# A change to a kernel

A Trainium2 kernel in raw Bass. Each change is traced through the code before it is run; then its result is given, and at the end why.

## The inputs

From the reference program:

~~~python
D_MODEL = 1024
BATCH = 1
SEQ = 256
DEPTH = 1
BRANCH_W = D_MODEL // 2
POOL_WINDOWS = (2, 4, 8, 16)
N_POOL_GROUPS = len(POOL_WINDOWS)
POOL_GROUP_W = BRANCH_W // N_POOL_GROUPS
DILATED_GROUPS = ((128, 1), (512, 4), (2048, 16))
N_ATT_GROUPS = len(DILATED_GROUPS)
HEAD_DIM = 64
HEADS_PER_GROUP = BRANCH_W // HEAD_DIM
N_ATT_HEADS = N_ATT_GROUPS * HEADS_PER_GROUP
QKV_W = N_ATT_HEADS * HEAD_DIM
Q_BLOCK = 128
NUM_BUCKETS = 32
MAX_DISTANCE = 1024
IN_W = 2 * BRANCH_W + 3 * QKV_W + BRANCH_W + 2 * D_MODEL
RMS_EPS = 1e-6
NEG_INF = -1e30
DEPTH_2 = 2
N_MIXERS = 2
N_CONV_LAYERS = (DEPTH_2 + N_MIXERS - 1) // N_MIXERS
N_ATTN_LAYERS = DEPTH_2 // N_MIXERS
CONV_WIDTH = 3
N_HEADS = 16
N_KV_HEADS = 4
HEAD_DIM_2 = D_MODEL // N_HEADS
GROUP = N_HEADS // N_KV_HEADS
WINDOW = 128
BLOCK = 128
NEG_INF_2 = -1e30
N_BUCKETS = 32
MAX_DISTANCE_2 = 128
PEER_HEADS = 8
N_KEYS = 128
N_EXPERTS = N_KEYS * N_KEYS
PEER_TOPK = 16
QUERY_DIM = 256
SUB_DIM = QUERY_DIM // 2
def setup_inputs(seed=0):
    out = dict(first_inputs(seed))
    for name, value in second_inputs(seed + 1).items():
        if name != "x":
            out[name + "_2"] = value
    return out
def setup_inputs(seed=0):
    import zlib
    import numpy as np
    out = dict(_drawn_inputs(seed))
    spreads = {}
    factors = {'b_gate': 8.0,
     'attn_norm_g_2': 8.0,
     'attn_sink_2': 8.0,
     'rel_bias_2': 8.0,
     'ffn_norm_g_2': 8.0,
     'peer_w_q_2': 3.716,
     'peer_subkeys_2': 3.732,
     'peer_u_2': 4.127,
     'peer_v_2': 3.7,
     'final_norm_g_2': 2.873}
    for name, (base, spread) in spreads.items():
        noise = np.random.default_rng([zlib.crc32(name.encode()), seed]).standard_normal(out[name].shape)
        drawn = base * np.exp(spread * noise) if base else spread * noise
        out[name] = __import__('jax').numpy.asarray(drawn.astype(out[name].dtype))
    for name, factor in factors.items():
        out[name] = (out[name] * factor).astype(out[name].dtype)
    return out
~~~

## The kernel

This version passes the check below. Parts that the changes do not touch are left out, as marked.

~~~python
from contextlib import ExitStack
import numpy as np
import concourse.bass as bass
from concourse import mybir
F32 = mybir.dt.float32
U32 = mybir.dt.uint32
ALU = mybir.AluOpType
ACT = mybir.ActivationFunctionType
AX_X = mybir.AxisListType.X
P = 128
SEQ = 256
D = 1024
TILES = SEQ // P
# ... lines 14 to 20 left out
NEWTON = (3.0, 12.0, 768.0)
BRANCH = 512
A_IN, A_GATE, Q1, K1, V1, B_GATE, G_LOG = 0, 512, 1024, 2560, 4096, 5632, 6144
GROUPS = ((128, 1), (512, 4), (2048, 16))
NG = len(GROUPS)
# ... lines 26 to 52 left out
C_ID, C_INV, C_IOTA = 0, 128, 1152
C_ALL = 1168
FILLS = ([0] + [1] * 12, [1] * 13, [1] * 12)
HEAD_W = NG * P
# ... lines 57 to 87 left out
    earlier = (UNITS * TOPK - turn + RING - 1) // RING if unit >= UNITS else 0
# ... lines 89 to 111 left out
def constants():
    c = np.zeros((P, C_ALL), np.float32)
    c[:, C_ID:C_ID + P] = np.eye(P)
    pos = np.arange(SEQ)
    for g in range(POOL_GROUPS):
        half = 1 << g
        count = np.minimum(pos + half - 1, SEQ - 1) - np.maximum(pos - half, 0) + 1
        c[:, C_INV + g * SEQ:C_INV + (g + 1) * SEQ] = np.float32(1) / count.astype(np.float32)
    c[:, C_IOTA:C_IOTA + TOPK] = np.arange(TOPK)
    return c
def build(nc, A, out):
    with ExitStack() as ctx:
        def sb(name, shape, dt=F32):
            return ctx.enter_context(nc.sbuf_tensor(name, shape, dt))
        def sem(name):
            return ctx.enter_context(nc.semaphore(name))
        ps = [ctx.enter_context(nc.psum_tensor(f"ps{i}", [P, 1024], F32)) for i in range(4)]
        psA, psB, psC, psD = ps
        wbuf = sb("wbuf", [P, 3, KC, 512])
        x = sb("x", [P, TILES, D])
        xn = sb("xn", [P, TILES, D])
        hT = sb("hT", [P, KC, SEQ])
        gain_row = sb("gain_row", [P, D])
        pf = sb("pf", [P, PF_ALL])
        const = sb("const", [P, C_ALL])
        sinks = sb("sinks", [P, HEADS2])
        sumsq = sb("sumsq", [P, TILES])
        meansq = sb("meansq", [P, TILES])
# ... lines 140 to 145 stand in the diff
        inv_count = const[:, C_INV:C_INV + 4 * SEQ].rearrange("p (g t) -> p g t", g=4)
        iota16 = const[:, C_IOTA:C_IOTA + TOPK]
        def at(first, *shape):
            n = int(np.prod(shape))
            v = arena[:, first:first + n]
            if len(shape) == 2:
                v = v.rearrange("p (a b) -> p a b", a=shape[0])
            elif len(shape) == 3:
                v = v.rearrange("p (a b c) -> p a b c", a=shape[0], b=shape[1])
            return v
        bias1 = at(0, TILES, HEADS1, ATT1)
        hT4 = at(6144, KC, TILES, 3 * CLASS)
        q1 = at(9216, NG, SEQ)
        k1 = at(9984, NG, SEQ)
        v1 = at(10752, TILES, NG * P)
        prob1 = at(11520, 4, ATT1)
        probT1 = at(13056, 4, 3, P)
        att1 = at(15360, TILES, BRANCH)
        hank0 = at(20480, HEADS1, REACH)
        hank4 = at(22544, HEADS1, 2, CLASS)
        raw = at(23568, KC, SEQ)
        row_diag = at(25616, TILES, P)
        ones = at(25872, P)
        root_row = at(26000, SEQ)
        row_diag2 = at(27392, P)
        ones2 = at(27520, P)
# ... lines 172 to 189 left out
        spare = const[:, C_INV:C_INV + 1024].rearrange("p (k c) -> p k c", k=2)
# ... lines 191 to 230 left out
        x_loaded = [sem(f"x_loaded{t}") for t in range(TILES)]
        const_loaded = sem("const_loaded")
        ident_loaded = sem("ident_loaded")
# ... lines 234 to 238 left out
        hank4_loaded = sem("hank4_loaded")
        hT4_done = sem("hT4_done")
        ones_ready = sem("ones_ready")
        roots_spread = sem("roots_spread")
        raw_act = sem("raw_act")
        raw_dve = sem("raw_dve")
        hT_scaled = sem("hT_scaled")
        first_landed = [sem(f"first_landed{g}") for g in range(NG)]
        bias2_loaded = [sem(f"bias2_loaded{t}") for t in range(TILES)]
        w4_landed = sem("w4_landed")
        wo2_landed = sem("wo2_landed")
        gain_loaded = sem("gain_loaded")
        subk_loaded = sem("subk_loaded")
        wpool_loaded = sem("wpool_loaded")
        w_landed = [sem(f"w_landed{b}") for b in range(3)]
        chunk_done = [sem(f"chunk_done{b}") for b in range(3)]
        sumsq_done = sem("sumsq_done")
        x_half = sem("x_half")
        sumsq_half = sem("sumsq_half")
        xn_half = sem("xn_half")
        out_half = sem("out_half")
        xn_done = sem("xn_done")
        half_turned = sem("half_turned")
        tile_turned = sem("tile_turned")
        tile_turned_act = sem("tile_turned_act")
        tile_turned_dve = sem("tile_turned_dve")
        dve_step = sem("dve_step")
# ... lines 266 to 271 stand in the diff
        exp1_done = sem("exp1_done")
        probT1_done = sem("probT1_done")
        probT1_copied = sem("probT1_copied")
        av1_done = sem("av1_done")
        att1_done = sem("att1_done")
        sig_done = sem("sig_done")
        gates_done = sem("gates_done")
        pooled_done = sem("pooled_done")
        mixed_done = sem("mixed_done")
        att1_turned = sem("att1_turned")
        ya_done = sem("ya_done")
        yb_done = sem("yb_done")
        merge_sig = sem("merge_sig")
        merged_done = sem("merged_done")
        x_added = sem("x_added")
        gc_copied = sem("gc_copied")
        conv_done = sem("conv_done")
        late_landed = [sem(f"late_landed{i}") for i in range(3)]
        near_done = sem("near_done")
        late_done = sem("late_done")
        edges_zero = sem("edges_zero")
        kv2_done = sem("kv2_done")
        k2_copied = sem("k2_copied")
        v2_copied = sem("v2_copied")
        q2_done = sem("q2_done")
        q2_copied = sem("q2_copied")
# ... lines 298 to 335 left out
        def cols(name, first):
            return A["blocks"][BLOCK_NAMES.index((name, first))].rearrange("p (k c) -> p k c", k=KC)
        def flat(b):
            return wbuf[:, b].rearrange("p k c -> p (k c)")
        def by_group(b):
            return flat(b)[:, 0:KC * HEAD_W].rearrange("p (g k c) -> p g k c", g=NG, k=KC)
        def by_chunk(b):
            return flat(b)[:, 0:KC * HEAD_W].rearrange("p (k c) -> p k c", k=KC)
        TURNED_TO = ((psA, psB), (psC, psD), (psD, psB), (psC, psD), (psA, psB))
        def bank1(u):
            return ps[2 + u // 2][:, (u % 2) * 512:(u % 2 + 1) * 512]
        def bank2(n, a):
            return (psB, psC)[n % 2][:, a * 512:(a + 1) * 512]
        def part_views(layer, part):
            h, t = part % PEER_HEADS, part // PEER_HEADS
            buf = (part - 1) % 2
            if part == 1 and layer:
                products, keyed = psA[:, 256:512], psA[:, 768:1024]
# ... lines 354 to 357 left out
        def first_views(layer):
            held, first = ((psD, 0), (psB, 384))[layer]
            return ([psA[:, m * 512:m * 512 + P] for m in range(2)], pqT[:, 1],
                    held[:].rearrange("p (a c) -> p a c", a=2)[:, :, first:first + P])
        def late_row(i, k):
            if i < 2 or k < 4:
                return late_w[i][:, k]
            return spare[:, k - 4] if k < 6 else spare2[:, k - 6]
        def near_columns(src, n):
            return src[:].rearrange("p (m t) -> p m t", m=4)[:, :, 0:n]
        def late_columns(i):
            return (psB[:, 0:512], psC[:, 512:1024], psB[:, 512:1024])[i].rearrange("p (m t) -> p m t", m=4)
        def tile_columns(n, t):
            return TURNED_TO[n][t][:].rearrange("p (c t) -> p c t", c=KC)
        block = ctx.enter_context(nc.Block())
        @block.sync
        def _(sp):
            def load_heads(i, b):
                sp.wait_ge(chunk_done[b], ONE + i)
                sp.dma_start(flat(b)[:, 0:KC * HEAD_W], A["heads"][i, b]).then_inc(w_landed[b], 16)
            def load_columns(h):
                half = slice(h * KC // 2, (h + 1) * KC // 2)
                sp.dma_start(hT[:, half], A["xT"][:, half]).then_inc(xT_loaded[h], 16)
            def load_first(g):
                sp.dma_start(flat(0)[:, g * KC * P:(g + 1) * KC * P], A["heads"][0, 0, :, g * KC * P:(g + 1) * KC * P])\
                    .then_inc(first_landed[g], 16)
            sp.dma_start(pf[:], A["pf"]).then_inc(param_loaded, 16)
            load_columns(0)
# ... lines 386 to 395 stand in the diff
            sp.dma_start(gain_row[:], A["final_gain"].partition_broadcast(P)).then_inc(gain_loaded, 16)
            for i in range(1, PAIRS1):
                for b in range(3):
                    load_heads(i, b)
            def load(b, use, src):
                if (b, use - 1) in FREED_BY:
                    reader, count = FREED_BY[b, use - 1]
                    sp.wait_ge({"queries": queries_done, "q2": q2_done, "kv2": kv2_done}[reader], count)
                else:
                    sp.wait_ge(chunk_done[b], ONE + done_value(b, use - 1))
                sp.dma_start(wbuf[:, b], src).then_inc(w_landed[b], 16)
            load(0, 4, cols("w_in", A_IN))
            load(1, 4, cols("w_in", A_GATE))
            load(2, 4, cols("w_in", B_GATE))
            for j in range(2):
                load(0, 5 + j, cols("w_in", G_LOG + j * 512))
                load(1, 5 + j, cols("w_in", G_LOG + D + j * 512))
                load(2, 5 + j, cols("w_proj", j * 512))
            load(0, 7, cols("w_out", 0))
            load(1, 7, cols("w_out", 512))
            load(2, 7, cols("conv_w_in", 2 * D))
            sp.wait_ge(mixed_done, 1)
            for i, first in enumerate((D, 2 * D)):
                sp.dma_start(late_w[i], cols("conv_w_in", first + 512)).then_inc(late_landed[i], 16)
            last_late = cols("conv_w_in", 512)
            sp.dma_start(late_w[2], last_late[:, 0:4]).then_inc(late_landed[2], 16)
# ... lines 422 to 425 left out
            sp.dma_start(subk, A["subk"][0].rearrange("p (c n) -> p c n", c=16)).then_inc(subk_loaded, 16)
            sp.dma_start(gain_row[:], A["ffn_norm_g_2"][0].partition_broadcast(P)).then_inc(gain_loaded, 16)
# ... lines 428 to 440 left out
            for c in range(2):
                sp.wait_ge(ring_free, RING + UNITS * TOPK - (2, 0)[c])
                sp.dma_start(wo2[c], cols("attn_w_o", c * 512)).then_inc(wo2_landed, 16)
            sp.dma_start(bias2[1][:, :, 0:SEQ], bass.AP(A["bias_rows2"].tensor, 0, [[1, P], [REL, HEADS2], [1, SEQ]])).then_inc(bias2_loaded[1], 16)
            sp.wait_ge(xn_done, step(3, 1))
            sp.dma_start(gain_row[:], A["ffn_norm_g_2"][1].partition_broadcast(P)).then_inc(gain_loaded, 16)
            sp.dma_start(last_gain, A["final_norm_g_2"].partition_broadcast(P)).then_inc(last_gain_loaded, 16)
            sp.wait_ge(keys_done, NPARTS)
            sp.dma_start(subk, A["subk"][1].rearrange("p (c n) -> p c n", c=16)).then_inc(subk_loaded, 16)
            load(*QUERY_FILLS[1][0], cols("peer_w_q1", 0))
            load(*OUT_FILL, cols("attn_w_o", 0))
            load(*QUERY_FILLS[1][1], cols("peer_w_q1", 512))
            sp.wait_ge(av2_done, 16)
            sp.dma_start(w4, cols("attn_w_o", 512)).then_inc(w4_landed, 16)
            load(*QUERY_FILLS[1][2], cols("peer_w_q1", 2 * 512))
            sp.wait_ge(out2_done, 1)
            sp.dma_start(w4, cols("peer_w_q1", 3 * 512)).then_inc(w4_landed, 16)
            sp.wait_ge(xn_done, step(6, 0))
            sp.dma_start(out[0:P], xn[:, 0]).then_inc(out_stored, 16)
            sp.wait_ge(xn_half, 1)
            sp.dma_start(out[P:2 * P, 0:512], xn[:, 1, 0:512]).then_inc(out_stored, 16)
            sp.wait_ge(xn_done, step(6, 1))
            sp.dma_start(out[P:2 * P, 512:D], xn[:, 1, 512:D]).then_inc(out_stored, 16)
            sp.wait_ge(out_stored, 48)
        @block.gpsimd
        def _(pool):
# ... lines 467 to 473 stand in the diff
                pool.dma_start(hank0[half], bass.AP(A["bias_rows1"].tensor, r, [[CLASSES, CLASS], [ROWS1, HEADS1], [1, REACH]]))\
                    .then_inc(hank0_loaded, 16)
            for r in range(2):
                half = slice(r * CLASS, (r + 1) * CLASS)
                for j in range(2):
                    pool.dma_start(hank4[half, :, j], bass.AP(A["bias_rows1"].tensor, REL + 2 * CLASS * (j ^ r),
                                                              [[1, CLASS], [ROWS1, HEADS1], [1, CLASS]])).then_inc(hank4_loaded, 16)
            nc.gpsimd.memset(uT[:], 0.0).then_inc(pads_zero, 1)
            pool.wait_ge(att1_done, 16)
            pool.dma_start(wpool, A["w_pool"][0].rearrange("g c d -> c g d")).then_inc(wpool_loaded, 16)
            pool.wait_ge(pooled_done, 1)
            nc.gpsimd.memset(cu[:], 0.0).then_inc(pads_zero, 1)
            def gathers(layer):
                if layer:
                    pool.wait_ge(x_added, 7)
                for unit in range(UNITS * layer, UNITS * (layer + 1)):
                    pool.wait_ge(expert_ready, unit + layer + (1 if unit == UNITS * layer else 2))
                    for g in range(UNIT_GROUPS):
                        if unit == UNITS * layer and g == UNIT_GROUPS // 2:
                            pool.wait_ge(expert_ready, unit + layer + 2)
                        for e in range(g * GROUP, (g + 1) * GROUP):
                            if unit == 0 and e in (3, 5, 7):
                                pool.wait_ge(late_done, e // 2)
                            if unit == 0 and e == 8:
                                pool.wait_ge(conv_done, 3)
                            if unit == UNITS and e == RING - 2:
# ... lines 500 to 502 left out
                            to, i = ring[:, place(unit, e)], apart_at(unit, e)
                            if i is None:
                                pool.indirect_dma_start(to, None, A[f"peer_uv{layer}"],
# ... lines 506 to 510 left out
                            halves = A[f"peer_uv{layer}"].rearrange("r (h d) -> (r h) d", h=2)
                            pool.indirect_dma_start(to[:, 0:D], None, halves, bass.IndirectOffsetOnAxis(ap=half_row[:, 0, i:i + 1], axis=0))\
                                .then_inc(half_landed[i], 16)
                            pool.indirect_dma_start(to[:, D:2 * D], None, halves, bass.IndirectOffsetOnAxis(ap=half_row[:, 1, i:i + 1], axis=0))\
                                .then_inc(landed[place(unit, e)], 16)
            gathers(0)
            pool.wait_ge(ring_free, RING + UNITS * TOPK - 5)
            pool.wait_ge(landed[place(UNITS - 1, TOPK - 2)], arrival(UNITS - 1, TOPK - 2))
            pool.dma_start(bias2[0][:, :, 0:SEQ], bass.AP(A["bias_rows2"].tensor, P, [[1, P], [REL, HEADS2], [1, SEQ]])).then_inc(bias2_loaded[0], 16)
            gathers(1)
        @block.scalar
        def _(act):
            def norm(k, t):
                nc.scalar.activation(xn[:, t], x[:, t], ACT.Square, accum_out=sumsq[:, t:t + 1]).then_inc(sumsq_done, 1)
            def norm_in_halves(layer):
                act.wait_ge(x_half, layer + 1)
                nc.scalar.activation(xn[:, 1, 0:512], x[:, 1, 0:512], ACT.Square, accum_out=small[:, 56:57]).then_inc(sumsq_half, 1)
                if layer == 0:
                    act.wait_ge(half_turned, 1)
                    for c in range(4):
                        last = nc.scalar.activation(hT[:, c, P:SEQ], tile_columns(3, 1)[:, c], ACT.Copy,
                                                    scale=pf[:, PF_ATT + c:PF_ATT + c + 1])
                    last.then_inc(tile_turned_act, 1)
                act.wait_ge(x_added, (6, 10)[layer])
                nc.scalar.activation(xn[:, 1, 512:D], x[:, 1, 512:D], ACT.Square, accum_out=sumsq[:, 1:2]).then_inc(sumsq_done, 1)
            def turned_out(n, t, gain):
                act.wait_ge(tile_turned, 2 * n + t - 1)
                src, to = tile_columns(n, t), slice(t * P, (t + 1) * P)
                if gain is None:
                    last = nc.scalar.activation(hT[:, 0:4, to], src[:, 0:4], ACT.Copy)
                else:
# ... lines 542 to 547 stand in the diff
                nc.scalar.activation(raw[:, c], hT[:, c], ACT.Copy, scale=pf[:, PF_NORM + c:PF_NORM + c + 1]).then_inc(raw_act, 1)
            act.wait_ge(xT_loaded[1], 16)
            for c in range(KC // 2, KC, 2):
                nc.scalar.activation(raw[:, c], hT[:, c], ACT.Copy, scale=pf[:, PF_NORM + c:PF_NORM + c + 1]).then_inc(raw_act, 1)
            for t in range(TILES):
                act.wait_ge(x_loaded[t], 16)
                norm(0, t)
            for i in range(PAIRS1):
                if i:
                    act.wait_ge(chunk_done[0], ONE + i + 1)
                    act.wait_ge(sc1_done, 4 * i)
                    nc.scalar.activation(q1.rearrange("p g (r a) -> p g r a", r=CLASSES),
                                         by_class(psA[:, 0:NG * SEQ].rearrange("p (g t) -> p g t", g=NG)), ACT.Copy,
                                         scale=HD ** -0.5).then_inc(q1_copied, 1)
                    act.wait_ge(chunk_done[1], ONE + i + 1)
                    nc.scalar.activation(k1.rearrange("p g (r a) -> p g r a", r=CLASSES),
                                         by_class(psB[:, 0:NG * SEQ].rearrange("p (g t) -> p g t", g=NG)), ACT.Copy)\
                        .then_inc(k1_copied, 1)
                for u in range(4):
                    act.wait_ge(max1_done, 4 * i + u + 1)
                    if i:
                        act.wait_ge(probT1_done, 4 * (i - 1) + u + 1)
                    nc.scalar.activation(prob1[:, u], bank1(u)[:, 0:ATT1], ACT.Exp, bias=small[:, u:u + 1], scale=-1.0,
                                         accum_out=small[:, 4 + u:5 + u]).then_inc(exp1_done, 1)
                act.wait_ge(chunk_done[2], ONE + i + 1)
                if i:
                    act.wait_ge(av1_done, 4 * i)
                lower, upper = slice(0, CLASS), slice(CLASS, P)
                halves = psB[:].rearrange("p (t c) -> p t c", t=TILES)
                nc.scalar.activation(v1[lower], halves[lower, :, 0:NG * P], ACT.Copy)
# ... lines 578 to 580 left out
            for n, (b, src, dst) in enumerate(((1, psB, sig_a), (2, psC, sig_b))):
                act.wait_ge(chunk_done[b], ONE + 5)
                nc.scalar.activation(dst, src[:], ACT.Sigmoid).then_inc(sig_done, 1)
            for j in range(2):
                act.wait_ge(merged_done, j) if j else act.wait_ge(gates_done, 2)
                for n, (b, src, dst) in ((1, (1, psB, sig_b)), (0, (0, psA, sig_a))):
# ... lines 587 to 599 left out
            nc.scalar.activation(gate_c, psB[:].rearrange("p (m t) -> p m t", m=4), ACT.Copy).then_inc(gc_copied, 1)
# ... lines 601 to 603 left out
            def softmax_exp(unit):
                act.wait_ge(topk_done, unit + (ONE + 1))
                scale = 1.0 if unit % UNITS else rinv[:, 0:1]
                nc.scalar.activation(gate_e, sel_v, ACT.Exp, bias=small[:, 8:9], scale=scale,
                                     accum_out=small[:, 9:10]).then_inc(gate_exp, 1)
            def first_queries_out(layer):
                q = NPARTS * layer
                products, turned, _ = first_views(layer)
# ... lines 612 to 617 left out
            def first_scores_out(layer):
                _, _, keyed = first_views(layer)
                act.wait_ge(first_lists_read, layer + 1)
                nc.scalar.activation(scores[:, 0, 0:2], keyed, ACT.Copy).then_inc(scores_ready, 1)
            def queries_out(layer, part):
                q = NPARTS * layer + part
                products, turned, _, _ = part_views(layer, part)
# ... lines 625 to 628 left out
            def scores_out(layer, part):
                q = NPARTS * layer + part
                _, _, keyed, kept = part_views(layer, part)
# ... lines 632 to 637 left out
            def keys_out(t):
                to = slice(t * P, (t + 1) * P)
                act.wait_ge(kv2_done, 2 * t + 1)
                nc.scalar.activation(kT2[:, :, to], psA[:, 0:2 * P].rearrange("p (c t) -> p c t", c=2), ACT.Copy).then_inc(k2_copied, 1)
            def values_out(t):
                act.wait_ge(kv2_done, 2 * t + 2)
                if t == 0:
                    nc.scalar.activation(v2[:, t], psA[:, 512:768], ACT.Copy).then_inc(v2_copied, 1)
                else:
                    act.wait_ge(xn_done, step(4, 1))
                    nc.scalar.activation(v2[:, t], psA[:, 512:768], ACT.Copy, scale=rinv[:, 1:2]).then_inc(v2_copied, 1)
            def peer(layer):
# ... lines 650 to 709 left out
                if layer == 0:
                    nc.scalar.activation(small[:, 60:61], ident[:, 0:1], ACT.Exp)
# ... lines 712 to 720 left out
            def attend(t):
# ... lines 722 to 726 left out
                def exp(n, a):
                    at_col = 2 * (n % 4) + a
                    act.wait_ge(max2_done, 2 * n + a + 1)
                    nc.scalar.activation(prob2[:, n % 3, a], prob2[:, n % 3, a], ACT.Exp, scale=-1.0,
                                         bias=small[:, 16 + at_col:17 + at_col],
                                         accum_out=small[:, 24 + at_col:25 + at_col]).then_inc(exp2_done, 1)
                for p in range(8 + 2):
                    if p >= 2:
                        copy_probs(8 * t + p - 2)
                    if t == 1 and p == 8:
                        nc.scalar.activation(small[:, 61:62], ident[:, 0:1], ACT.Gelu)
# ... lines 738 to 759 left out
        def _(pe):
# ... lines 761 to 771 left out
                pe.wait_ge(tile_turned_dve, 2 * n + t - 1)
            def tile_product(dst, b, m, t):
                for k in range(KC):
                    last = mm(dst[:, m * SEQ + t * P:m * SEQ + (t + 1) * P], wbuf[:, b, k, m * P:(m + 1) * P],
                              hT[:, k, t * P:(t + 1) * P], start=(k == 0), stop=(k == KC - 1))
                return last
            def mixer(n, t, j, src, halves=None, first=0, count=KC):
                b, use = MIXER_FILLS[n][j]
                pe.wait_ge(w_landed[b], landed_value(b, use))
                for k in range(first, first + count):
                    if halves is not None and k in (0, KC // 2):
                        pe.wait_ge(halves, 1 if k == 0 else 2)
                    last = mm(ps[t][:, j * 512:(j + 1) * 512], src[:, k, t * P:(t + 1) * P], wbuf[:, b, k],
                              start=(k == 0), stop=(k == KC - 1), skip_group_check=count < KC)
                if first + count < KC:
                    return
                if t == 1:
                    last.then_inc(chunk_done[b], 1)
                elif j == 1:
                    last.then_inc(mixer_out, 1)
            def columns(dst, b, use, src=hT, k0=0, k1=KC, count=True):
                pe.wait_ge(w_landed[b], landed_value(b, use))
                for m in range(4):
                    for k in range(k0, k1):
                        last = mm(dst[:, m * SEQ:(m + 1) * SEQ], wbuf[:, b, k, m * P:(m + 1) * P], src[:, k - k0],
                                  start=(k == k0), stop=(k == k1 - 1))
# ... lines 798 to 804 stand in the diff
                for g in range(NG):
# ... lines 806 to 811 stand in the diff
                    pe.wait_ge(first_landed[g], 16)
                    for k in range(KC):
                        if g == 0:
                            pe.wait_ge(raw_dve if k % 2 else raw_act, k // 2 + 1)
                        last = mm(psA[:, g * SEQ:(g + 1) * SEQ], by_group(0)[:, g, k], raw[:, k],
                                  start=(k == 0), stop=(k == KC - 1))
                last.then_inc(chunk_done[0], 1)
                pe.wait_ge(xn_done, step(0, 1))
                for t in range(TILES):
                    spread = mm(psD[:, 512 + t * P:512 + (t + 1) * P], ones, row_diag[:, t], start=True, stop=True)
                spread.then_inc(roots_spread, 1)
            def project_values(i):
                pe.wait_ge(w_landed[2], landed_value(2, i))
                pe.wait_ge(k1_copied, i + 1)
                pe.wait_ge(hT4_done, 1)
                for t in range(TILES):
                    for first, cols_of in ((0, slice(0, 2 * P)), (CLASS, slice(2 * P, 3 * P))):
                        for k in range(KC):
                            last = mm(psB[:, t * 512 + cols_of.start:t * 512 + cols_of.stop], hT4[:, k, t, first:first + P],
                                      by_chunk(2)[:, k, cols_of], start=(k == 0), stop=(k == KC - 1))
                last.then_inc(chunk_done[2], 1)
            def scores_of(i, t):
                for a in range(2):
                    if i:
                        pe.wait_ge(att1_done, 4 * (i - 1) + 2 * t + a + 1)
                for a in range(2):
                    rows = slice(HD * a, HD * a + HD)
                    mm(bank1(2 * t + a)[:, 0:SEQ], q1[rows, 0, t * P:(t + 1) * P], k1[rows, 0], start=True, stop=True)
                for r in range(2):
                    for j in range(2):
                        g, own = 1 + (j ^ r), slice((2 * t + r) * CLASS, (2 * t + r + 1) * CLASS)
                        for a in range(2):
                            rows = slice(HD * a, HD * a + HD)
                            last = mm(bank1(2 * t + a)[r * CLASS:(r + 1) * CLASS, SEQ + j * CLASS:SEQ + (j + 1) * CLASS],
                                      q1[rows, g, own], k1[rows, g, own], start=True, stop=True)
# ... lines 847 to 876 left out
            for i in range(PAIRS1):
                if i == 0:
                    first_queries()
                    project(psB, 1, 0, raw)
                else:
                    if i == 1:
                        pe.wait_ge(hT_scaled, 1)
                    project(psA, 0, i)
                    pe.wait_ge(v1_copied, i)
                    project(psB, 1, i)
                pe.wait_ge(q1_copied, i + 1)
                if i:
                    attended(i - 1, psA)
                pe.wait_ge(k1_copied, i + 1)
# ... lines 891 to 896 left out
            columns(psA, 0, 4)
            attended(PAIRS1 - 1, psB)
            times_v(PAIRS1 - 1, 3)
            pe.wait_ge(probT1_copied, 4 * PAIRS1)
            columns(psB, 1, 4)
# ... lines 902 to 909 left out
            for g in range(POOL_GROUPS):
                last = mm(psA[:, g * SEQ:(g + 1) * SEQ], wpool[:, g], pooled[:, g], start=True, stop=True)
            last.then_inc(mixed_done, 1)
            for j in range(2):
# ... lines 914 to 917 left out
                columns(psB, 1, 5 + j)
                if j == 0:
                    pe.wait_ge(ya_done, 1)
                columns(psA, 0, 5 + j)
# ... lines 922 to 925 left out
                columns(psC, 2, 5 + j, src=yaT, k0=0, k1=4, count=False)
                columns(psD, 2, 5 + j, src=ybT, k0=4, k1=8)
# ... lines 928 to 939 left out
            conv_columns(0, psA, 0, range(4))
            pe.wait_ge(x_added, 2)
            conv_columns(1, psB, 0, range(3))
            pe.wait_ge(xn_done, step(2, 1))
            turn(1, 1, xn)
            conv_columns(1, psB, 0, range(3, 4))
            turned_in(1, 1)
            conv_columns(0, psA, 1, range(4)).then_inc(chunk_done[0], 1)
            conv_columns(1, psB, 1, range(4)).then_inc(chunk_done[1], 1)
# ... lines 949 to 967 left out
            near(2, psB, P)
# ... lines 969 to 976 left out
            def query_product(to, layer, part, m, first=0, end=KC):
                t, col = part // PEER_HEADS, (2 * (part % 2) + m) * P
                w = query_weights(layer, part)
                for k in range(first, end):
                    last = mm(to, w[:, k, col:col + P], hT[:, k, t * P:(t + 1) * P], start=(k == 0), stop=(k == KC - 1))
                return last
            def queries(layer, part, m):
                q = NPARTS * layer + part
                products, _, _, _ = part_views(layer, part)
# ... lines 986 to 992 left out
            def keys(layer, part):
                q = NPARTS * layer + part
                _, turned, keyed, _ = part_views(layer, part)
# ... lines 996 to 1014 left out
            def tile_keys(t, c, first=0, end=KC):
                b = KV_FILL[0]
                for k in range(first, end):
                    last = mm(psA[:, c * P:(c + 1) * P], wbuf[:, b, k, c * P:(c + 1) * P], hT[:, k, t * P:(t + 1) * P],
# ... lines 1019 to 1021 left out
            def tile_values(t, first=0, end=KC):
                b = KV_FILL[0]
                for k in range(first, end):
                    last = mm(psA[:, 512:768], hT[:, k, t * P:(t + 1) * P], wbuf[:, b, k, 256:512], start=(k == 0), stop=(k == KC - 1))
# ... lines 1026 to 1090 left out
            def peer(layer):
                base = UNITS * layer
                def weighted(unit, t, g):
                    n = unit * UNIT_GROUPS + g
                    for e in range(g * GROUP, (g + 1) * GROUP):
                        if apart_at(unit, e) is not None:
# ... lines 1097 to 1175 left out
            pe.wait_ge(ones_ready, 2)
            pe.wait_ge(xn_done, step(4, 1))
            mm(psA[:, 768:896], ones2, row_diag2, start=True, stop=True).then_inc(roots_spread, 1)
# ... lines 1179 to 1204 left out
        def _(dve):
# ... lines 1206 to 1218 left out
            def root_of(k, t, halves=None):
                m, y, z = meansq[:, t:t + 1], root[:, t:t + 1], rinv[:, t:t + 1]
                if halves is None:
                    dve.wait_ge(sumsq_done, step(k, t))
                    link(nc.vector.tensor_scalar(m, sumsq[:, t:t + 1], -UP / D, -UP * EPS, ALU.mult, ALU.add))
                else:
                    dve.wait_ge(sumsq_half, halves + 1)
                    link(nc.vector.tensor_scalar(small[:, 57:58], small[:, 56:57], -UP / D, -UP * EPS, ALU.mult, ALU.add))
                    dve.wait_ge(sumsq_done, step(k, t))
                    link(nc.vector.scalar_tensor_tensor(out=m, in0=sumsq[:, t:t + 1], scalar=-UP / D, in1=small[:, 57:58],
# ... lines 1229 to 1231 left out
                for n, three in enumerate(NEWTON):
                    to = z if n == len(NEWTON) - 1 else y
                    link(nc.vector.scalar_tensor_tensor(out=z, in0=y, scalar=m, in1=y, op0=ALU.mult, op1=ALU.mult))
                    link(nc.vector.scalar_tensor_tensor(out=to, in0=z, scalar=three, in1=y, op0=ALU.add, op1=ALU.mult))
            def scaled(t, gains, dst, halves=None):
                z = rinv[:, t:t + 1]
                if dst is None:
# ... lines 1239 to 1243 left out
                elif gains is not None:
                    dve.wait_ge(gain_loaded, 16 * gains)
                for part in (slice(0, D),) if halves is None else (slice(0, 512), slice(512, D)):
                    if gains is None:
# ... lines 1248 to 1257 left out
            def turned_out(n, t, gain):
                dve.wait_ge(tile_turned, 2 * n + t - 1)
                src, to = tile_columns(n, t), slice(t * P, (t + 1) * P)
                if gain is None:
                    last = nc.vector.tensor_copy(hT[:, 4:8, to], src[:, 4:8])
                elif n in (2, 4):
                    gains = pf[:, gain + 4:gain + 8].unsqueeze(2).to_broadcast([P, 4, P])
                    last = nc.vector.tensor_tensor(hT[:, 4:8, to], src[:, 4:8], gains, ALU.mult)
                else:
                    for c in range(4, 8):
                        last = nc.vector.tensor_scalar(hT[:, c, to], src[:, c], pf[:, gain + c:gain + c + 1], None, ALU.mult)
                last.then_inc(tile_turned_dve, 1)
            def residual(n, t):
                if t == 0:
                    dve.wait_ge(mixer_out, n + 1)
                elif n < 2:
                    for b, use in MIXER_FILLS[n]:
                        dve.wait_ge(chunk_done[b], ONE + use + 1)
                else:
                    dve.wait_ge(chunk_done[OUT_FILL[0]], ONE + done_value(*OUT_FILL))
                    dve.wait_ge(out2_done, 1)
                nc.vector.tensor_tensor(x[:, t], ps[t][:], x[:, t], ALU.add).then_inc(x_added, 1)
            nc.vector.memset(ones, 1.0).then_inc(ones_ready, 1)
            dve.wait_ge(param_loaded, 16)
            for c in range(1, KC, 2):
                dve.wait_ge(xT_loaded[c // 4], 16)
                nc.vector.tensor_scalar(raw[:, c], hT[:, c], pf[:, PF_NORM + c:PF_NORM + c + 1], None, ALU.mult).then_inc(raw_dve, 1)
# ... lines 1285 to 1292 stand in the diff
                                                          op0=ALU.mult, op1=ALU.mult)
                return last
            dve.wait_ge(raw_act, KC // 2)
            dve.wait_ge(raw_dve, KC // 2)
            dve.wait_ge(roots_spread, 1)
# ... lines 1298 to 1312 stand in the diff
                nc.vector.tensor_copy(bias1[:, t, :, 0:SEQ].rearrange("p h (r a) -> p h r a", r=CLASSES), back)
            dve.wait_ge(hank4_loaded, 64)
            for t in range(TILES):
                last = nc.vector.tensor_copy(bias1[:, t, :, SEQ:ATT1].rearrange("p h (j a) -> p h j a", j=2), hank4[:, :, :, ::-1])
            link(last)
            def row_max(i, u):
                t, a = u // 2, u % 2
                dve.wait_ge(sc1_done, 4 * i + 2 * t + 2)
                nc.vector.tensor_tensor_reduce(out=bank1(u)[:, 0:ATT1], in0=bank1(u)[:, 0:ATT1], in1=bias1[:, t, 2 * i + a],
                                               scale=-1.0, scalar=-LOWEST, op0=ALU.add, op1=ALU.min,
                                               accum_out=small[:, u:u + 1]).then_inc(max1_done, 1)
            def copy_probs(i, u, turned):
                dve.wait_ge(probT1_done, 4 * i + u + 1)
                if i:
                    dve.wait_ge(av1_done, 4 * (i - 1) + u + 1)
                nc.vector.tensor_copy(probT1[:, u], turned[:, (u % 2) * 512:(u % 2) * 512 + ATT1].rearrange("p (m t) -> p m t", m=3))\
                    .then_inc(probT1_copied, 1)
            def output(i, u):
                t, a = u // 2, u % 2
                link(nc.vector.reciprocal(small[:, 10 + u:11 + u], small[:, 4 + u:5 + u]))
                dve.wait_ge(av1_done, 4 * i + u + 1)
                nc.vector.tensor_scalar(att1[:, t, i * P + a * HD:i * P + a * HD + HD], bank1(u)[:, ATT1:ATT1 + HD],
                                        small[:, 10 + u:11 + u], None, ALU.mult).then_inc(att1_done, 1)
            def attended(i, turned):
                copy_probs(i, 0, turned)
                copy_probs(i, 1, turned)
# ... lines 1339 to 1344 left out
            for i in range(PAIRS1):
                if i:
                    attended(i - 1, psA)
                for u in range(4):
                    row_max(i, u)
            attended(PAIRS1 - 1, psB)
# ... lines 1351 to 1353 left out
            link(nc.vector.tensor_copy(uT[:, :, PAD:PAD + SEQ], psA[:].rearrange("p (g t) -> p g t", g=4)))
# ... lines 1355 to 1368 left out
            nc.vector.tensor_tensor(gate_a, psB[:], sig_a, ALU.mult).then_inc(gates_done, 1)
# ... lines 1370 to 1377 left out
            for g in range(POOL_GROUPS):
                last = nc.vector.scalar_tensor_tensor(out=yaT[:, g], in0=psA[:, g * SEQ:(g + 1) * SEQ],
# ... lines 1380 to 1412 left out
            nc.vector.tensor_tensor(cT[:, 0:4], psA[:].rearrange("p (m t) -> p m t", m=4), cacc[:], ALU.mult).then_inc(conv_done, 1)
# ... lines 1414 to 1419 left out
            nc.vector.tensor_tensor(cT[:, 4:8, 0:P], near_columns(psB, P), cacc[:, :, 0:P], ALU.mult).then_inc(conv_done, 1)
# ... lines 1421 to 1428 left out
            def peer(layer, attend=None):
# ... lines 1430 to 1438 left out
                def first_lists():
                    _, _, keyed = first_views(layer)
# ... lines 1441 to 1465 left out
                def first_largest():
                    nc.vector.tensor_scalar(small[:, 8:9], sel_v[:, 0:1], rinv[:, 0:1], -1.0, ALU.mult, ALU.mult).then_inc(topk_done, 1)
                def largest_sum():
                    nc.vector.tensor_scalar(small[:, 8:9], sel_v[:, 0:1], -1.0, None, ALU.mult).then_inc(topk_done, 1)
# ... lines 1470 to 1534 left out
                def gates(v):
                    unit = base + v
                    dve.wait_ge(gate_exp, unit + 1)
                    link(nc.vector.reciprocal(small[:, 14:15], small[:, 9:10]))
                    nc.vector.tensor_scalar(gate[:, unit % 2], gate_e, small[:, 14:15], None, ALU.mult).then_inc(gate_ready, 1)
# ... lines 1540 to 1543 left out
                def dots(v, g):
                    unit = base + v
                    for e in range(g * GROUP, (g + 1) * GROUP):
                        if apart_at(unit, e) is None:
# ... lines 1548 to 1559 left out
                def tile_out():
                    dve.wait_ge(ring_free, RING + TOPK * (base + PEER_HEADS))
                    nc.vector.tensor_tensor(x[:, 0], psA[:], x[:, 0], ALU.add).then_inc(x_added, 1)
# ... lines 1563 to 1587 left out
                for n in range(UNITS * UNIT_GROUPS):
# ... lines 1589 to 1607 left out
                    if layer == 0:
                        if n == TURNED2_AT:
                            turned_out(3, 0, PF_ATT)
                        if n == Q2_OUT_AT:
                            queries2_out(0, 0, psC)
                            nc.vector.memset(ones2, 1.0).then_inc(ones_ready, 1)
                dve.wait_ge(out_half, layer + 1)
                nc.vector.tensor_tensor(x[:, 1, 0:512], psB[:, 0:512], x[:, 1, 0:512], ALU.add).then_inc(x_half, 1)
                dve.wait_ge(ring_free, RING + TOPK * (base + UNITS))
                nc.vector.tensor_tensor(x[:, 1, 512:D], psB[:, 512:D], x[:, 1, 512:D], ALU.add).then_inc(x_added, 1)
                if layer:
                    norm(6, 1, 4, xn, halves=1)
            def queries2_out(t, c, src):
                dve.wait_ge(q2_done, 2 * t + c + 1)
                rows = src[:, c * 512:(c + 1) * 512].rearrange("p (j t) -> p j t", j=4)
                to = qT[:, 4 * c:4 * c + 4, t * P:(t + 1) * P]
                if t == 0:
                    nc.vector.tensor_scalar(to, rows[:, :, ::-1], HD ** -0.5, None, ALU.mult).then_inc(q2_copied, 1)
                else:
                    nc.vector.scalar_tensor_tensor(out=to, in0=rows[:, :, ::-1], scalar=HD ** -0.5,
                                                   in1=root_row2[:, ::-1].unsqueeze(1).to_broadcast([P, 4, P]),
                                                   op0=ALU.mult, op1=ALU.mult).then_inc(q2_copied, 1)
            def attend(t):
                def row_max(n, a):
# ... lines 1632 to 1636 left out
                    nc.vector.tensor_tensor_reduce(out=prob2[:, n % 3, a], in0=bank2(n, a)[:, 0:BIAS2],
                                                   in1=bias2[t][:, 8 * (p // 4) + 4 * a + p % 4], scale=-1.0, scalar=-LOWEST,
                                                   op0=ALU.add, op1=ALU.min, accum_out=small[:, 16 + at_col:17 + at_col])\
                        .then_inc(max2_done, 1)
                def normalise(n):
                    first = 2 * (n % 4)
                    dve.wait_ge(exp2_done, 2 * n + 2)
                    link(nc.vector.reciprocal(small[:, 32 + first:34 + first], small[:, 24 + first:26 + first]))
                    for a in range(2):
                        last = nc.vector.tensor_scalar(prob2[:, n % 3, a, 0:SEQ], prob2[:, n % 3, a, 0:SEQ],
                                                       small[:, 32 + first + a:33 + first + a], None, ALU.mult)
# ... lines 1648 to 1670 left out
            for held in (psB, psC):
# ... lines 1672 to 1675 left out
            link(nc.vector.tensor_copy(root_row2, psA[:, 768:896]))
            dve.wait_ge(kv2_done, 3)
            nc.vector.tensor_tensor(kT2[:, :, P:SEQ], psA[:, 0:2 * P].rearrange("p (c t) -> p c t", c=2),
# ... lines 1679 to 1681 left out
def kernel(**inputs):
    import concourse.bacc as bacc
    from concourse.bass_utils import run_bass_kernel_spmd
    def raw(name):
# ... lines 1686 to 1688 left out
    arrays = {n: raw(n) for n in ("x", "w_pool", "final_gain", "attn_sink_2", "ffn_norm_g_2", "final_norm_g_2")}
    for layer in range(2):
        arrays[f"peer_uv{layer}"] = np.concatenate([raw("peer_u_2")[layer], raw("peer_v_2")[layer]], axis=1)
    qkv, wo = raw("attn_w_qkv_2")[0], raw("attn_w_o_2")[0]
# ... lines 1693 to 1697 left out
    w_in = chunks(raw("w_in")[0])
    sources = {"w_in": w_in, "w_proj": chunks(np.concatenate([raw("w_proj_a")[0], raw("w_proj_b")[0]], axis=0)),
               "w_out": chunks(raw("w_out")[0]), "conv_w_in": chunks(raw("conv_w_in_2")[0]), "conv_w_out": chunks(raw("conv_w_out_2")[0]),
               "peer_w_q0": chunks(raw("peer_w_q_2")[0]), "peer_w_q1": chunks(raw("peer_w_q_2")[1]),
# ... lines 1702 to 1704 left out
    for i in range(PAIRS1):
        for first in (Q1, K1, V1):
            by_groups = np.stack([w_in[:, :, first + g * 512 + i * P:first + g * 512 + (i + 1) * P] for g in range(NG)], axis=1)
            heads.append((by_groups if first != V1 else by_groups.transpose(0, 2, 1, 3)).reshape(P, KC * HEAD_W))
    arrays["heads"] = np.stack(heads).reshape(PAIRS1, 3, P, KC * HEAD_W)
    arrays["subk"] = np.ascontiguousarray(raw("peer_subkeys_2").transpose(0, 4, 1, 2, 3).reshape(2, P, 16 * NKEYS))
    arrays["pf"] = np.concatenate([feature_columns(raw(n)) for n in (
        "norm_gain", "conv_norm_g_2", "attn_norm_g_2", "pool_scale", "b_gate", "conv_w_2", "ffn_norm_g_2")], axis=1)
    arrays["const"] = constants()
    classes1, classes2 = bias_classes()
    arrays["bias_rows1"] = np.ascontiguousarray(np.concatenate([
        bias_rows(raw("rel_bias")[:, n * HEADS1:(n + 1) * HEADS1], classes1[n]) for n in range(NG)], axis=1))
    arrays["bias_rows2"] = np.ascontiguousarray(bias_rows(raw("rel_bias_2"), classes2))
    arrays["xT"] = np.ascontiguousarray(raw("x")[0].T.reshape(KC, P, SEQ).transpose(1, 0, 2))
# ... lines 1719 to 1725 left out
~~~

## The check

Each version is built for the chip and then run in the instruction-level simulator with its race detector on. The run must end, and the outputs must be finite and agree with the reference within bounds. A version can fail by a data race, a semaphore race, a deadlock, NaN or inf, wrong values, a read of memory that it has not written, or a refusal by the build. The simulator fills memory that was never written with NaN and refuses most reads of bytes that still belong to an earlier tile.

## Change 1, to the kernel above

~~~diff
--- before.py
+++ after.py
@@ -140,6 +140,7 @@
         root = sb("root", [P, TILES])
         rinv = sb("rinv", [P, TILES])
         small = sb("small", [P, 64])
+        sb("before_ring", [P, 120])
         arena = sb("arena", [P, 32128])
         ident = const[:, C_ID:C_ID + P]
         last_gain = const[:, C_INV:C_INV + D]
@@ -266,6 +267,7 @@
         act_step = sem("act_step")
         q1_copied = sem("q1_copied")
         k1_copied = sem("k1_copied")
+        first_groups_done = sem("first_groups_done")
         v1_copied = sem("v1_copied")
         sc1_done = sem("sc1_done")
         max1_done = sem("max1_done")
@@ -386,10 +388,10 @@
             load_first(0)
             load_columns(1)
             load_first(1)
+            sp.dma_start(const[:, C_ID:C_ID + P], A["const"][:, C_ID:C_ID + P]).then_inc(ident_loaded, 16)
             for t in range(TILES):
                 sp.dma_start(x[:, t], A["x"][0, t * P:(t + 1) * P]).then_inc(x_loaded[t], 16)
             load_first(2)
-            sp.dma_start(const[:, C_ID:C_ID + P], A["const"][:, C_ID:C_ID + P]).then_inc(ident_loaded, 16)
             load_heads(0, 1)
             load_heads(0, 2)
             sp.dma_start(const[:, C_INV:C_ALL], A["const"][:, C_INV:C_ALL]).then_inc(const_loaded, 16)
@@ -467,7 +469,7 @@
             for s in counts_from_one:
                 pool.sem_inc(s, ONE)
             pool.sem_inc(ring_free, RING)
-            pool.wait_ge(ident_loaded, 16)
+            pool.wait_ge(x_loaded[1], 16)
             pool.dma_start(sinks[:], A["attn_sink_2"][0].partition_broadcast(P)).then_inc(sinks_loaded, 16)
             for r in range(2):
                 half = slice(r * CLASS, (r + 1) * CLASS)
@@ -542,6 +544,8 @@
                     for c in range(4):
                         last = nc.scalar.activation(hT[:, c, to], src[:, c], ACT.Copy, scale=pf[:, gain + c:gain + c + 1])
                 last.then_inc(tile_turned_act, 1)
+            act.wait_ge(ones_ready, 1)
+            nc.scalar.activation(small[:, 62:63], ones[:, 0:1], ACT.Square)
             act.wait_ge(param_loaded, 16)
             act.wait_ge(xT_loaded[0], 16)
             for c in range(0, KC // 2, 2):
@@ -798,7 +802,7 @@
                 if count:
                     last.then_inc(chunk_done[b], 1)
             pe.wait_ge(ones_ready, 1)
-            for _ in range(10):
+            for _ in range(12):
                 mm(psD[:, 0:P], ones, ones, start=True, stop=True)
             def project(dst, b, i, src=hT):
                 pe.wait_ge(w_landed[b], landed_value(b, i))
@@ -806,6 +810,8 @@
                     for k in range(KC):
                         last = mm(dst[:, g * SEQ:(g + 1) * SEQ], by_group(b)[:, g, k], src[:, k],
                                   start=(k == 0), stop=(k == KC - 1))
+                    if src is raw and g == NG - 2:
+                        last.then_inc(first_groups_done, 1)
                 last.then_inc(chunk_done[b], 1)
             def first_queries():
                 for g in range(NG):
@@ -1285,8 +1291,8 @@
             dve.wait_ge(ident_loaded, 16)
             for t in range(TILES):
                 norm(0, t, None, None)
-            def scaled_out(to, src):
-                for g in range(NG):
+            def scaled_out(to, src, groups):
+                for g in groups:
                     last = nc.vector.scalar_tensor_tensor(out=to[:, g].rearrange("p (r a) -> p r a", r=CLASSES),
                                                           in0=src[:, g * SEQ:(g + 1) * SEQ].rearrange("p (a r) -> p r a", r=CLASSES),
                                                           scalar=HD ** -0.5 if to is q1 else 1.0, in1=root_row.rearrange("p (a r) -> p r a", r=CLASSES),
@@ -1298,15 +1304,17 @@
             link(nc.vector.tensor_copy(root_row, psD[:, 512:512 + SEQ]))
             nc.vector.tensor_tensor(hT[:], raw, root_row.unsqueeze(1).to_broadcast([P, KC, SEQ]), ALU.mult).then_inc(hT_scaled, 1)
             dve.wait_ge(chunk_done[0], ONE + 1)
-            scaled_out(q1, psA).then_inc(q1_copied, 1)
+            scaled_out(q1, psA, range(NG)).then_inc(q1_copied, 1)
             dve.wait_ge(hT_scaled, 1)
             classes = by_class(hT)
             for t in range(TILES):
                 nc.vector.tensor_copy(hT4[:, :, t, 0:P].rearrange("p k (r a) -> p k r a", r=2), classes[:, :, 2 * t:2 * t + 2])
                 last = nc.vector.tensor_copy(hT4[:, :, t, P:3 * CLASS], classes[:, :, 2 * t])
             last.then_inc(hT4_done, 1)
+            dve.wait_ge(first_groups_done, 1)
+            scaled_out(k1, psB, range(NG - 1))
             dve.wait_ge(chunk_done[1], ONE + 1)
-            scaled_out(k1, psB).then_inc(k1_copied, 1)
+            scaled_out(k1, psB, (NG - 1,)).then_inc(k1_copied, 1)
             dve.wait_ge(hank0_loaded, 32)
             for t in range(TILES):
                 back = by_class(hank0[:, :, 2 * t:2 * t + SEQ][:, :, ::-1])
~~~

### Trace

1. The hunks, in order.
- H1: a new unnamed SBUF tensor `before_ring`, [128, 120] fp32, placed before `arena`.
- H2: a new semaphore `first_groups_done`.
- H3: the SP load of `const[:, C_ID:C_ID + P]` (`ident_loaded`) moves ahead of the `x` loads and `load_first(2)`.
- H4: Pool waits on `x_loaded[1] >= 16` instead of `ident_loaded >= 16`.
- H5: ScalarE waits on `ones_ready >= 1`, then squares `ones[:, 0:1]` into `small[:, 62:63]`.
- H6: 12 warm-up matmuls into `psD[:, 0:P]` instead of 10.
- H7: `project` increments `first_groups_done` on the last matmul of `g == 1` when `src is raw`.
- H8: `scaled_out` takes `groups`.
- H9: the `k1` evacuation of `psB` splits into groups 0 and 1 after `first_groups_done`, and group 2 after `chunk_done[1]`.

2. H1. The growth is 480 bytes per partition. The visible large tensors are `wbuf` 3·8·512·4 = 49152, `x` 8192, `xn` 8192, `hT` 8192, `gain_row` 4096, `const` 4672, `arena` 128512, `small` 256, and four [P, 2] tensors at 32 bytes. The sum is 211296. `pf` and `sinks` come on top, and `PF_ALL` is left out. From the host list, `pf` would hold roughly 8+8+8+4+16+24+16 = 84 columns, or 336 bytes, and `sinks` 64 bytes. That makes about 211700, and about 212180 with the new 480. The Trainium skill page "SBUF — State Buffer" gives about 208 KiB = 212992 usable after the descriptor scratch. About 800 bytes remain before padding, so the printed sizes fit. The tensor is never read or written.

3. H3. `ident_loaded` still receives one DMA and 16 counts. VectorE keeps `dve.wait_ge(ident_loaded, 16)` before `norm(0, t, None, None)`. `row_diag`, made there, reaches TensorE through `xn_done`. Issuing the DMA earlier removes no wait from any consumer.

4. H4. Did the removed wait guard any Pool access? The Pool DMAs that follow write `sinks`, `hank0` (arena 20480 to 22544) and `hank4` (22544 to 23568), and read DRAM only. None of them touches `ident`. `x_loaded[1]` has one DMA of 16, so the wait can be met by one increment only. SP issues that DMA with no wait before it, so the Pool `sem_inc` lines and this wait form no cycle. Later Pool work waits on `att1_done` 16, far downstream of VectorE's `ident_loaded` wait.

5. H5, the read. `ones` is `at(25872, P)`, written by `nc.vector.memset(ones, 1.0).then_inc(ones_ready, 1)`. The second increment of `ones_ready` comes from the `ones2` memset deep inside `peer(0)`. That point depends on ScalarE work issued after this wait, so the value 1 can only come from the first memset. SBUF in and SBUF out in fp32 is legal, and `Square` is already used by `norm`.

6. H5, the write. Who else touches column 62 of `small`? The printed users are 0–7, 8–9, 10–13, 14, 16–31, 32–39, 56, 57, 60 and 61. None is 62, and the new value is never read. The activation carries no semaphore. Could a later write to the bytes of `ones` race with this read? The next ScalarE instructions increment `raw_act`, and the Trainium skill page "PSUM — Partial Sum Buffer" calls the ScalarE queue strict FIFO. Any later reuse of arena 25872 lies behind many ScalarE increments; those reusers are left out.

7. H6. Each warm-up matmul has `start=True, stop=True` into bank 0 of `psD`. Two more change no data that is read. The `spread` matmuls go to `psD[:, 512:768]`, the other bank.

8. H7, which calls fire. `project(psB, 1, 0, raw)` passes the object `raw`, so `src is raw` holds once, at i = 0. The other calls use the default `hT`. `first_queries` has its own loop. `first_groups_done` therefore goes from 0 to 1 exactly once, on the matmul g = 1, k = 7. `chunk_done[1]` stays on g = 2, k = 7, a different instruction, so no matmul carries two increments.

9. H9, the banks. `psB` is [128, 1024] fp32, and a bank holds 512 fp32, so the tensor covers two banks.
- g = 0 writes columns 0:256, the first bank.
- g = 1 writes columns 256:512, the first bank.
- g = 2 writes columns 512:768, the second bank.

After `first_groups_done >= 1`, VectorE reads `src[:, 0:256]` and `src[:, 256:512]` while TensorE may still write 512:768. Is this a bank collision? The reads lie in the first bank and the writes in the second, so the two engines never meet in one bank.

10. Is g = 0 complete when the g = 1 increment fires? The Trainium skill page "TensorE: Matmul & The Clock Gate" states that matmuls start and end in program order, so an increment on the last one covers the earlier ones. The `start=True` of g = 1 clears the written-bits of the first bank after g = 0 has finished its sum, and the data stays. The start of g = 2 clears only the second bank's bits.

11. The next writer of the first bank of `psB` is `project_values(0)`, behind `pe.wait_ge(k1_copied, i + 1)`. `k1_copied` now rides on the g = 2 instruction, the last of the three on VectorE. Before the change the increment was also on the last of three, with g = 0 and g = 1 carrying none. The instruction sequence and the carrier are identical, and only the position of the waits differs. The count is still one increment for i = 0, followed by ScalarE's increments for i = 1 onward. TensorE reads `k1` in `scores_of` after the same `k1_copied` wait.

12. H9, the other operands. `root_row` is written under `link(...)` before the `q1` evacuation. The destinations `k1[:, 0]`, `k1[:, 1]` and `k1[:, 2]` are disjoint, and this is the first write of `k1`. Each instruction takes one PSUM tensor input. H8 with `range(NG)` reproduces the former `q1` loop.

13. Deadlock. TensorE reaches g = 1 of `project(psB, ...)` after `first_landed`, `raw_act`, `raw_dve`, `xn_done` at `step(0, 1)` and `w_landed[1]`. VectorE supplies its part of these before the new wait. ScalarE's new wait needs only VectorE's first instruction. The wait on `first_groups_done` is met earlier than the former wait on `chunk_done[1]`, so no cycle is added. One more semaphore is allocated; the total cannot be counted, since part of the list is left out.

14. Weighing. No step leads to a fault. The riskiest new access is VectorE's read of `psB[:, 0:512]` during TensorE's writes to `psB[:, 512:768]`. It is closed by `last.then_inc(first_groups_done, 1)` at `g == NG - 2` and by the bank boundary at column 512. The remaining doubt is the thin SBUF margin of step 2, which the printed sizes clear. The version should pass.

Verdict before the run: it passes the check (chance of passing: 85 in 100).

### Result

The version passed the check. It also gave the right result on a Trainium2 chip.

## Why change 1 passed

A near version failed with a data race:

~~~text
PsumBankConflict: PSUM bank conflict (core 0): DVE READ(ps1) and the earlier PE WRITE(ps1) both use PSUM bank 2, partitions 0-31, and nothing orders them: the earlier instruction is PE instruction #54 and engine DVE is only synchronized with PE instructions through #46.
Prior Instruction I-5794 :  PE Matmult out=[dt.float32@ps1_set+256:[[1024, 128], [1, 256]]] in=[dt.float32@arena_set+25360:[[32128, 128], [1, 256]], dt.float32@wbuf_set+6016:[[12288, 128], [1, 128]]] start_tensor_calc=False stop_tensor_calc=True tile_size=(128, 128) tile_position=(0, 0)  update:S[first_group_done]++1
[cut]
~~~

From that version to this one:

~~~diff
--- before.py
+++ after.py
@@ -268,5 +268,5 @@
         q1_copied = sem("q1_copied")
         k1_copied = sem("k1_copied")
-        first_group_done = sem("first_group_done")
+        first_groups_done = sem("first_groups_done")
         v1_copied = sem("v1_copied")
         sc1_done = sem("sc1_done")
@@ -811,6 +811,6 @@
                         last = mm(dst[:, g * SEQ:(g + 1) * SEQ], by_group(b)[:, g, k], src[:, k],
                                   start=(k == 0), stop=(k == KC - 1))
-                    if src is raw and g < NG - 1:
-                        last.then_inc(first_group_done, 1)
+                    if src is raw and g == NG - 2:
+                        last.then_inc(first_groups_done, 1)
                 last.then_inc(chunk_done[b], 1)
             def first_queries():
@@ -1312,7 +1312,6 @@
                 last = nc.vector.tensor_copy(hT4[:, :, t, P:3 * CLASS], classes[:, :, 2 * t])
             last.then_inc(hT4_done, 1)
-            for g in range(NG - 1):
-                dve.wait_ge(first_group_done, g + 1)
-                scaled_out(k1, psB, (g,))
+            dve.wait_ge(first_groups_done, 1)
+            scaled_out(k1, psB, range(NG - 1))
             dve.wait_ge(chunk_done[1], ONE + 1)
             scaled_out(k1, psB, (NG - 1,)).then_inc(k1_copied, 1)
~~~

The exposed place is VectorE's early read of `psB` (`ps1`) while TensorE is still inside `project(psB, 1, 0, raw)`. The PSUM page cited in step 6 gives the rule: a bank holds 512 fp32, and two engines on one bank and quadrant collide even at different addresses. With `SEQ = 256`, groups 0 and 1 fill columns 0:512, one bank; group 2 fills 512:768, the next bank.

The lines that keep it right are `if src is raw and g == NG - 2:` and `dve.wait_ge(first_groups_done, 1)`. VectorE enters the first bank only after its last matmul, and reads group 2 only after `chunk_done[1]`.

The near version incremented on `g < NG - 1` and ran `dve.wait_ge(first_group_done, g + 1)` per group. At g = 0 it read columns 0:256 after group 0 alone. The message names the write: PE instruction #54, `out=...ps1_set+256`, 256 columns, `stop_tensor_calc=True`, `update:S[first_group_done]++1`, which is the last matmul of group 1. VectorE was synchronized only through #46, eight matmuls earlier, the end of group 0. The reading instruction is cut off, but the only VectorE instruction between the wait for 1 and the wait for 2 on `first_group_done` is `scaled_out(k1, psB, (g,))` at g = 0. No run of the near version on a chip is shown; the same page describes such an overlap as a hardware error with wrong reads.

The trace in hindsight. The forecast was right. Step 9 decided it: the bank boundary at column 512 puts groups 0 and 1 together and group 2 apart; step 10 covered group 0 by matmul order. One sentence of step 4 is false: not all later Pool work waits on `att1_done` 16, since `nc.gpsimd.memset(uT[:], 0.0)` stands before that wait and now follows `x_loaded[1]` instead of `ident_loaded`. The step did not examine this memset, the place of `uT` is not printed, and only the clean run clears it. Step 2's sum of 211296 recounts, but its `pf` and `sinks` sizes were guesses, since `PF_ALL` and `HEADS2` are not printed. Step 3's path from `row_diag` through `xn_done`, step 6's list of `small` users and reusers of `ones`, and step 13's semaphore total rested on left-out lines. The accepted build settles the SBUF margin and the semaphore count; the clean run settles column 62 of `small` for the race detector.

To carry over. When a PSUM evacuation is split to start before the producing matmuls end, map each piece's columns to banks of 512 fp32 and check that the early wait covers every matmul into the bank and quadrant being read, except those that themselves wait for the read. Disjoint columns inside one bank and quadrant do not separate two engines.
